# A change to a kernel

A Trainium2 kernel in raw Bass. Each change is traced through the code before it is run; then its result is given, and at the end why.

## The inputs

From the reference program:

~~~python
D_MODEL = 1024
BATCH = 1
SEQ = 1024
DEPTH = 2
DEC_BATCH = 8
DEC_SEQ = 16
PAST_LEN = 1024
CHUNK = 64
N_MIXERS = 2
N_ATT_LAYERS = (DEPTH + 1) // 2
N_MLP_LAYERS = DEPTH // 2
N_HEADS = 8
QK_NOPE_DIM = 128
QK_ROPE_DIM = 64
V_HEAD_DIM = 128
Q_LORA_RANK = 384
KV_LORA_RANK = 256
ROPE_THETA = 10000.0
Q_BLOCK = 128
SGU_CHUNK = 128
SGU_WIDTH = D_MODEL
SGU_GROUPS = 8
SGU_GROUP_DIM = SGU_WIDTH // SGU_GROUPS
D_FF = 4 * D_MODEL
EPS = 1e-6
kernel_name = 'hybrid_mla_chunkmlp_streaming_step'
_drawn_inputs = setup_inputs
def setup_inputs(seed: int = 0) -> dict:
    key = jax.random.key(seed)
    ks = iter(jax.random.split(key, 48))
    def nrm(shape, scale):
        return jax.random.normal(next(ks), shape, jnp.float32) * scale
    def gain(shape):
        return 1.0 + nrm(shape, 0.05)
    NA, NB = N_ATT_LAYERS, N_MLP_LAYERS
    return {
        'x_prompt': nrm((BATCH, SEQ, D_MODEL), 1.0),
        'x_sample': nrm((DEC_BATCH, DEC_SEQ, D_MODEL), 1.0),
        'cache_ckv': nrm((NA, DEC_BATCH, PAST_LEN, KV_LORA_RANK), 1.0),
        'cache_kpe': nrm((NA, DEC_BATCH, PAST_LEN, QK_ROPE_DIM), 1.0),
        'c_prompt': nrm((BATCH, D_MODEL), 1.0),
        'c_sample': nrm((DEC_BATCH, D_MODEL), 1.0),
        'ada_w': nrm((DEPTH, D_MODEL, 6 * D_MODEL), 0.5 * D_MODEL ** -0.5),
        'ada_b': nrm((DEPTH, 6 * D_MODEL), 0.02),
        'norm1_g': gain((DEPTH, D_MODEL)),
        'norm2_g': gain((DEPTH, D_MODEL)),
        'ffn_w1': nrm((DEPTH, D_MODEL, D_FF), D_MODEL ** -0.5),
        'ffn_w2': nrm((DEPTH, D_FF, D_MODEL), D_FF ** -0.5),
        'mla_w_in': nrm((NA, D_MODEL, Q_LORA_RANK + KV_LORA_RANK + QK_ROPE_DIM), D_MODEL ** -0.5),
        'mla_g_qa': gain((NA, Q_LORA_RANK)),
        'mla_g_kva': gain((NA, KV_LORA_RANK)),
        'mla_w_q_up': nrm((NA, Q_LORA_RANK, N_HEADS * (QK_NOPE_DIM + QK_ROPE_DIM)), Q_LORA_RANK ** -0.5),
        'mla_w_uk': nrm((NA, KV_LORA_RANK, N_HEADS, QK_NOPE_DIM), KV_LORA_RANK ** -0.5),
        'mla_w_uv': nrm((NA, KV_LORA_RANK, N_HEADS, V_HEAD_DIM), KV_LORA_RANK ** -0.5),
        'mla_g_qn': gain((NA, QK_NOPE_DIM)),
        'mla_g_qr': gain((NA, QK_ROPE_DIM)),
        'mla_g_kn': gain((NA, QK_NOPE_DIM)),
        'mla_g_kr': gain((NA, QK_ROPE_DIM)),
        'mla_w_o': nrm((NA, N_HEADS * V_HEAD_DIM, D_MODEL), (N_HEADS * V_HEAD_DIM) ** -0.5),
        'cm_w_in': nrm((NB, D_MODEL, 2 * SGU_WIDTH), D_MODEL ** -0.5),
        'cm_g_v': gain((NB, SGU_WIDTH)),
        'cm_w_s': nrm((NB, SGU_GROUPS, SGU_CHUNK, SGU_CHUNK), SGU_CHUNK ** -0.5),
        'cm_b_s': gain((NB, SGU_GROUPS, SGU_CHUNK)),
        'cm_w_o': nrm((NB, SGU_WIDTH, D_MODEL), SGU_WIDTH ** -0.5),
    }
def setup_inputs(seed=0):
    import zlib
    import numpy as np
    out = dict(_drawn_inputs(seed))
    spreads = {}
    factors = {'cache_ckv': 3.66,
     'cache_kpe': 6.95,
     'mla_g_qa': 8.0,
     'mla_g_qn': 8.0,
     'mla_g_qr': 8.0,
     'mla_g_kn': 8.0,
     'cm_b_s': 5.901}
    for name, (base, spread) in spreads.items():
        noise = np.random.default_rng([zlib.crc32(name.encode()), seed]).standard_normal(out[name].shape)
        drawn = base * np.exp(spread * noise) if base else spread * noise
        out[name] = __import__('jax').numpy.asarray(drawn.astype(out[name].dtype))
    for name, factor in factors.items():
        out[name] = (out[name] * factor).astype(out[name].dtype)
    return out
~~~

## The kernel

This version passes the check below. Parts that the changes do not touch are left out, as marked.

~~~python
from contextlib import ExitStack
import numpy as np
import concourse.bass as bass
from concourse import mybir
F32 = mybir.dt.float32
F32R = mybir.dt.float32r
BF16 = mybir.dt.bfloat16
ALU = mybir.AluOpType
ACT = mybir.ActivationFunctionType
AX = mybir.AxisListType
P = 128
D = 1024
KT = D // P
SEQ = 1024
NB = 8
TS = 16
TT = SEQ // P + 1
NTOK = TT * P
SAMPLE = TT - 1
# ... lines 20 to 45 left out
    def sem(self, name):
        sem = self.nc.alloc_semaphore(f"{self.name}_{name}")
        Phase.semaphores.append(sem)
        return sem
    def sems(self, name, n):
        return [self.sem(f"{name}{i}") for i in range(n)]
class Steps:
    def __init__(self, eng, sem):
        self.eng, self.sem, self.n, self.base = eng, sem, 0, 0
    def then(self, ins):
        self.n += 1
        ins.then_inc(self.sem, 1)
    def done(self):
        self.eng.wait_ge(self.sem, self.base + self.n)
    def run(self, ins):
        self.then(ins)
        self.done()
# ... lines 63 to 66 left out
def f(ap):
    return ap.bitcast(F32)
# ... lines 69 to 98 left out
    rows = io["mod"][layer].rearrange("b (s j n) -> s j b n", j=4, n=n)
# ... lines 100 to 144 left out
        mod_tab_in, mod_w_used, mod_step = ph.sem("mod_tab_in"), ph.sem("mod_w_used"), ph.sem("mod_step")
# ... lines 146 to 158 left out
        stored = ph.sems("stored", 2)
# ... lines 160 to 452 left out
def prompt_attention_phase(nc, psum, io, ident, c_silu, cqT, ckvT, krT):
    PAIRS = H // 2
# ... lines 455 to 466 left out
    before = [sum(len(c) for c in chunks[:n]) for n in range(N + 1)]
    C = before[N]
    assert C % 2 == 0
    with Phase(nc, "patt") as ph:
# ... lines 471 to 507 left out
        s_ready = ph.sem("s_ready")
# ... lines 509 to 516 left out
        stored = ph.sems("stored", 2)
        gg_ready = ph.sem("gg_ready")
        mod_w_in, mod_tab_in = ph.sem("mod_w_in"), ph.sem("mod_tab_in")
        mod_w_used = ph.sem("mod_w_used")
# ... lines 521 to 525 left out
        with nc.Block() as block:
# ... lines 527 to 534 left out
                def load_mod_w(p, i):
                    sp.wait_ge(mod_w_used, p * 4 + (i + 1))
                    sp.dma_start(mod_w[:], io["ada_w_att"][p * 2 + i // 2, i % 2]).then_inc(mod_w_in, 16)
# ... lines 538 to 671 left out
            def _(dve):
                def tile(p, t, step):
# ... lines 674 to 676 left out
                    for j in range(2):
# ... lines 678 to 680 left out
                        last = dve.scalar_tensor_tensor(q_tok[:, s, j, :], q[:, 0:DN], rs[:, s, j:j + 1], gg[:],
# ... lines 682 to 879 left out
        q_ready, sq_ready, ss_ready, r_ready = ph.sem("q_ready"), ph.sem("sq_ready"), ph.sem("ss_ready"), ph.sem("r_ready")
# ... lines 881 to 883 left out
        lat_f_ready, wide_ready, s_raw, done = ph.sem("lat_f_ready"), ph.sem("wide_ready"), ph.sem("s_raw"), ph.sem("done")
# ... lines 885 to 1031 left out
def sample_attention_phase(nc, psum, io, ident, wuk, qe, qrT, s_new):
    T = PAST // P
    CW = 384
    LAST = D - 2 * CW
    KEYS = PAST + TS
    PT, SB = 7, 6
    with Phase(nc, "satt") as ph:
# ... lines 1039 to 1065 left out
        sq_ready = ph.sem("sq_ready")
# ... lines 1067 to 1070 left out
        s_ready = ph.sem("s_ready")
# ... lines 1072 to 1080 left out
        out_raw, out_ready, stored = ph.sem("out_raw"), ph.sem("out_ready"), ph.sem("stored")
# ... lines 1082 to 1092 left out
        with nc.Block() as block:
# ... lines 1094 to 1295 left out
            def _(pe):
# ... lines 1297 to 1328 left out
                def after(b, slot):
# ... lines 1330 to 1376 left out
SF = 2
SLABS = FT // SF
GT = 3
GN = NTOK // GT
# ... lines 1381 to 1387 stand in the diff
PAIRS = TT // 2
FIRST, SECOND = (0, 1, 2, 6), (3, 4, 5, 7)
A11, A12, A22, A21, S1, S2, S4 = range(7)
S3 = A21
B11, B21, B22, T1, T2, B12, T4 = range(7)
T3 = B12
P2, P3, P4, P7, P1, P6, P5 = range(7)
FACTORS = {P1: (A11, B11), P2: (A12, B21), P3: (S4, B22), P4: (A22, T4), P5: (S1, T1), P6: (S2, T2), P7: (S3, T3)}
JOBS = (P1, P6, P2, P3, P7, P4, P5)
READ, EVICTED = JOBS[0::2], JOBS[1::2]
N_READ, N_EVICT, N_JOBS = 4 * PAIRS + 2, 3 * PAIRS, 7 * PAIRS + 2
# ... lines 1399 to 1411 stand in the diff
    if t == SAMPLE:
        return PAIRS
    return (FIRST if t in FIRST else SECOND).index(t)
class Half:
    def __init__(self, nc, ph, layer):
        def sb(name, kb, shape, dt=F32):
            return place(nc, f"half{layer}_{name}", kb, shape, dt)
        self.layer = layer
# ... lines 1420 to 1434 left out
        self.acc = sb("acc", w, [P, PAIRS, 7, 512])
        self.acc8 = sb("acc8", w + 56, [P, D])
        def both(name, kb, shape):
            return sb(f"{name}_raw", kb, shape), sb(f"{name}_lo", kb, shape, F32R)
        s_raw, s_lo = both("s012", 206, [P, 3, 7, P])
# ... lines 1440 to 1442 left out
        self.s_raw = [s_raw[:, j] for j in range(3)] + [s3_raw[:], s8_raw[:]]
        self.s_lo = [s_lo[:, j] for j in range(3)] + [s3_lo[:], s8_lo[:]]
        self.s_hi = [sb(f"s_hi{j}", kb, [P, 7 if j < PAIRS else 3, P], F32R)
                     for j, kb in enumerate((136, 139.5, 174, 154, 144.5))]
        self.w1_raw, self.w1_lo = zip(*(both(f"w1_{i}", 146 + 4 * i, [P, KT, P]) for i in range(SF)))
        self.w1_hi = [sb(f"w1_hi{i}", 162 + 4 * i, [P, KT, P], F32R) for i in range(SF)]
        self.w2_raw, self.w2_lo = both("w2", 178, [P, 7, 512])
        self.w2_hi = sb("w2_hi", 192, [P, 7, 512], F32R)
        self.upd = [sb(f"upd{i}", kb, [P, 512]) for i, kb in enumerate((170, 172))]
        self.gates = [sb("gate_prompt", 184, [P, D]), sb("gate_sample", 198, [P, D])]
        self.makes_mod = layer == 0
# ... lines 1454 to 1456 left out
        def sem(name):
            return ph.sem(f"{name}{layer}")
        def sems(name, n):
            return ph.sems(f"{name}{layer}_", n)
# ... lines 1461 to 1464 left out
        self.gated, self.x_ready, self.x_stored = sem("gated"), sem("x_ready"), sems("x_stored", 2)
# ... lines 1466 to 1469 left out
        self.w1_in, self.w2_in, self.gates_in = sems("w1_in", SF), sem("w2_in"), sem("gates_in")
        self.w1_hi_ready, self.w1_ready = sem("w1_hi_ready"), sem("w1_ready")
        self.t_ready, self.w2_hi_ready, self.w2_ready = sem("t_ready"), sem("w2_hi_ready"), sem("w2_ready")
        self.hid_ready, self.relu_ready = sem("hid_ready"), sem("relu_ready")
# ... lines 1474 to 1481 stand in the diff
    def hidden_parts(self, u):
        i, n = u % 2, u // 2
        if n < 2:
            return [self.s012[:, :, ((A11, A21), (A12, A22))[i][n], :]]
        s3 = self.s_raw[3]
        return [s3[:, A11:A21 + 1:A21 - A11, :] if i == 0 else s3[:, A12:A22 + 1, :], self.s_raw[PAIRS][:, i, :]]
    def rows(self, t):
        if t == SAMPLE:
            return self.acc8[:]
        c = 0 if t in FIRST else 2
        return self.acc[:, pair_of(t), c:c + 2, :].rearrange("p a n -> p (a n)")
# ... lines 1493 to 1518 left out
        def sem(name):
            return ph.sem(f"gate_{name}")
# ... lines 1521 to 1539 left out
def w_slot(n):
# ... lines 1541 to 1550 left out
def mlp_stages(nc, psum, io, ident, c_silu):
    layer_io = ((io["x"], io["x_mid"]), (io["x_mid"], io["y"]))
    mixT = io["mixT"].rearrange("k p n -> p k n")
    mod_psum = psum[:, MOD_BANK, 0:FFN_N]
    LAST = SLABS - 1
    with Phase(nc, "mlp") as ph, nc.Block() as block:
        first, second, g = Half(nc, ph, 0), Half(nc, ph, 1), Gate(nc, ph)
        power_set = ph.sem("power_set")
        @block.sync
        def _(sp):
# ... lines 1561 to 1581 left out
            def load_w2(a, s):
                for i, slots in enumerate(((B11, B12), (B21, B22))):
                    for half in range(2):
                        sp.dma_start(a.w2_raw[:, slots[half], :],
                                     io["w2"][a.layer, s * SF + i, :, half * 512:half * 512 + 512]).then_inc(a.w2_in, 16)
            def load_mod_w(a, s, q):
                sp.dma_start(a.mod_w[:], io["ada_w_ffn"][s, q // 2, :, (q % 2) * MQ:(q % 2 + 1) * MQ, :]
# ... lines 1589 to 1601 stand in the diff
# ... lines 1602 to 1625 left out
            def next_w1(a, s):
                sp.wait_ge(a.hid_ready, s * U + U)
                for i in range(SF):
                    load_w1(a, s + 1, i)
# ... lines 1630 to 1638 left out
            def load_w(n):
                half, k = n // KT, n % KT
                if w_before(n) >= 0:
                    sp.wait_ge(g.w_ready, w_before(n) + 1)
                sp.dma_start(g.raw[w_slot(n)][:], io["cm_w_in"][k, :, (1 - half) * D:(2 - half) * D]
                             ).then_inc(g.raw_in[w_slot(n)], 16)
# ... lines 1645 to 1666 left out
# ... lines 1667 to 1694 stand in the diff
            load_w(6)
            load_w(7)
# ... lines 1697 to 1708 left out
            for b in range(NB):
                rows = slice(b * TS, (b + 1) * TS)
# ... lines 1711 to 1753 left out
# ... lines 1754 to 1761 stand in the diff
        def _(act):
# ... lines 1763 to 1785 left out
            def split_w1(a, s, i):
                act.wait_ge(a.w1_in[i], s * 16 + 16)
                act.activation(a.w1_hi[i][:], a.w1_raw[i][:], ACT.Copy).then_inc(a.w1_hi_ready, 1)
# ... lines 1789 to 1794 left out
            def relu(a, s, u):
                act.wait_ge(a.hid_ready, s * U + (u + 1))
                h = psum[:, H_BANK + u % H_BANKS, 0:GN].rearrange("p (g n) -> p g n", n=P)
                g0 = 0
                for x in a.hidden_parts(u):
                    g1 = g0 + (x.shape[1] if len(x.shape) == 3 else 1)
                    last = act.activation(x, h[:, g0:g1, :] if len(x.shape) == 3 else h[:, g0, :], ACT.Relu)
                    g0 = g1
                last.then_inc(a.relu_ready, 1)
            def split_s(a, s, j):
                act.wait_ge(a.sum_ready if j < 3 else a.sum3_ready, s + 1)
                act.activation(a.s_hi[j][:], a.s_raw[j], ACT.Copy).then_inc(a.s_hi_ready, 1)
            def evict(a, s, j, first):
                for m, product in enumerate(EVICTED):
                    n = 7 * j + JOBS.index(product)
                    act.wait_ge(a.f_ready, s * N_JOBS + (n + 1))
                    if first:
                        out = a.acc[:, j, product, :]
# ... lines 1813 to 1819 stand in the diff
            def out_evicts(a, s, first):
                evict(a, s, 0, first)
                if first:
                    act.wait_ge(a.x_stored[1], 16 * (TT // 2))
# ... lines 1824 to 1830 left out
            def hidden(a, s):
                relu(a, s, 0)
                relu(a, s, 1)
                split_w2(a, s)
                relu(a, s, 2)
                split_w2_sums(a, s)
                relu(a, s, 3)
                inner(a, s)
# ... lines 1839 to 1846 left out
            def plain_slab(a, s):
                relu(a, s, 0)
                relu(a, s, 1)
                split_w2(a, s)
# ... lines 1851 to 1859 stand in the diff
                    act.activation(a.s_hi[j][:, 0:n], a.s_raw[j][:, 0:n], ACT.Copy).then_inc(a.s_hi_ready, 1)
                if s < LAST:
                    for i in range(SF):
# ... lines 1863 to 1950 left out
            for n in range(5, KT):
# ... lines 1952 to 1958 stand in the diff
# ... lines 1959 to 2006 left out
        def _(pool):
# ... lines 2008 to 2021 left out
            def add(a, s, n):
                part = a.acc[:, n // 3, EVICTED[n % 3], :]
                pool.wait_ge(a.evicted, s * N_EVICT + (n + 1))
                pool.wait_ge(a.added, s * N_EVICT + (n + 1) - N_EVICT)
                pool.tensor_tensor(part, part, a.upd[n % UPDS][:], ALU.add).then_inc(a.added, 1)
            def sums_3(a, s):
# ... lines 2028 to 2062 stand in the diff
            pool.memset(g.power, -0.5).then_inc(power_set, 1)
# ... lines 2064 to 2069 left out
            with pool.Fori(1, FAST) as s:
                sums_3(first, s)
# ... lines 2072 to 2085 stand in the diff
            pool.memset(g.ws[64:, 0, :, 0:64], 0.0).then_inc(g.ws_ready, 1)
# ... lines 2087 to 2096 left out
            for t in range(TT):
                rms(second, step, t)
            sums_3(second, 0)
            with pool.Fori(1, FAST) as s:
                sums_3(second, s)
# ... lines 2102 to 2109 stand in the diff
                return t.rearrange("p (a n) -> p a n", a=2)
            def split_wo(a, k):
                dve.wait_ge(a.wo_hi_ready, k + 1)
                dve.tensor_tensor(a.w_lo[:, k, :], a.w_raw[k % len(a.w_raw)][:], f(a.w_hi[:, k, :]), ALU.subtract
# ... lines 2114 to 2132 left out
            def norm(a, t):
# ... lines 2134 to 2141 left out
                dve.tensor_tensor(h, h, a.shift_t[:], ALU.add).then_inc(a.h_ready, 1)
            def split_hT(a, t):
                for half in range(2):
                    dve.wait_ge(a.hT_hi_ready, 2 * t + half + 1)
# ... lines 2146 to 2155 stand in the diff
                    dve.wait_ge(a.t_ready, s + 1)
                dve.tensor_tensor(a.w2_lo[:, slots, :], a.w2_raw[:, slots, :], f(a.w2_hi[:, slots, :]), ALU.subtract
                                  ).then_inc(a.w2_ready, 1)
            def w2_sums(a, s, step):
# ... lines 2160 to 2164 left out
                dve.tensor_tensor(w[:, T4, :], w[:, B21, :], w[:, T2, :], ALU.subtract).then_inc(a.t_ready, 1)
            def square(a, s, u):
                dve.wait_ge(a.relu_ready, s * U + (2 + u + 1))
# ... lines 2168 to 2191 stand in the diff
                    else:
                        dve.wait_ge(a.read, s * N_READ + (4 * j + m + 1 - N_READ))
                        dve.tensor_tensor(acc, acc, bank, ALU.add).then_inc(a.read, 1)
# ... lines 2195 to 2229 stand in the diff
                dve.wait_ge(a.mod_w_used, s * 4 + 4)
                dve.wait_ge(a.mod_tab_in, s * 16 + 16)
                dve.wait_ge(a.mod_stored, s * 64 + 64)
                mod_finish(dve, step, a.mod[:], mod_psum, a.mod_tab[:, BIAS, :], a.mod_tab).then_inc(a.mod_ready, 1)
            def steps(a, s):
                step = Steps(dve, a.dve_step)
# ... lines 2236 to 2296 stand in the diff
                        update(a, slot - 1)
# ... lines 2298 to 2309 left out
                step = steps(a, 0)
                w2_sums(a, 0, step)
# ... lines 2312 to 2317 stand in the diff
                inner(a, 0, step)
                outputs(a, 0, True)
            def gate_norm(t):
# ... lines 2321 to 2328 left out
                scale, shift = (g.first_scale, g.first_shift) if t < 2 else (g.scale_t, g.shift_t)
# ... lines 2330 to 2352 left out
            def gated(t):
                dve.wait_ge(g.mix_raw, t + 1)
                dve.wait_ge(g.z_ready, z_done(t, 3))
                for i in range(G):
                    u = g.z[:, t % 2, i * P:(i + 1) * P]
                    last = dve.scalar_tensor_tensor(u, psum[:, 6 + i // 4, (i % 4) * P:(i % 4 + 1) * P],
# ... lines 2359 to 2365 left out
            with dve.Fori(1, FAST) as s:
# ... lines 2367 to 2376 stand in the diff
                    split_w(v // 2 - 1)
# ... lines 2378 to 2381 left out
                if v == 14:
# ... lines 2383 to 2388 stand in the diff
            gate_hT(1)
# ... lines 2390 to 2413 left out
            with dve.Fori(1, FAST) as s:
# ... lines 2415 to 2424 stand in the diff
# ... lines 2425 to 2431 left out
            def product(a, t):
# ... lines 2433 to 2437 left out
            def transposes(a, t):
# ... lines 2439 to 2441 left out
                for k in range(KT):
                    mm = pe.transpose(psum[:, k // 4, (k % 4) * P:(k % 4 + 1) * P],
# ... lines 2444 to 2453 stand in the diff
                             a.hT[0][:, k, n * GN:(n + 1) * GN], a.hT[1][:, k, n * GN:(n + 1) * GN],
                             k == 0, k == KT - 1)
                mm.then_inc(a.hid_ready, 1)
            def mod_part(a, s, q):
                pe.wait_ge(a.mod_w_in, s * 64 + 16 * (q + 1))
                if q == 0:
                    pe.wait_ge(a.mod_ready, s + 1)
                mod_products(pe, mod_psum, c_silu, a.mod_w, q * MQ, MQ, FFN_N, q == 0, q == 3
                             ).then_inc(a.mod_w_used, 1)
            def product_of(a, bank, j, s_slot, w_slot, first, last):
                return mm3(pe, psum[:, bank, :], a.s_hi[j][:, s_slot, :], a.s_lo[j][:, s_slot, :],
                           a.w2_hi[:, w_slot, :], a.w2_lo[:, w_slot, :], first, last)
            def free_bank(a, s, n):
                j, place = n // 7, n % 7
                if place % 2:
# ... lines 2469 to 2499 stand in the diff
                t, half = ORDER[s - FAST][v // 2], v % 2
                j = pair_of(t)
                if v == 0:
                    pe.wait_ge(a.w2_ready, s * 2 + 2)
# ... lines 2504 to 2525 stand in the diff
# ... lines 2526 to 2536 left out
                hidden(a, 0, 3)
                pe.wait_ge(a.hT_ready, 2 * TT)
# ... lines 2539 to 2545 stand in the diff
# ... lines 2546 to 2553 left out
            def gate_product(t, n):
                part = n // 2
# ... lines 2556 to 2588 left out
# ... lines 2589 to 2603 stand in the diff
# ... lines 2604 to 2636 left out
def build_program(nc, io):
    Phase.semaphores = []
    with ExitStack() as ctx:
        psum = ctx.enter_context(nc.psum_tensor("psum", [P, 8, 512], F32))
        ident = ctx.enter_context(nc.sbuf_tensor("ident", [P, P], F32))
# ... lines 2642 to 2675 left out
    def rows(w):
        return w.reshape(-1, P, w.shape[-1])
    ada_w = a("ada_w")
    def steps(w, n):
        return w.reshape(2, HK, P, -1, 4 * n).transpose(3, 0, 2, 1, 4)
# ... lines 2681 to 2722 left out
    half = DR // 2
# ... lines 2724 to 2754 left out
~~~

## The check

Each version is built for the chip and then run in the instruction-level simulator with its race detector on. The run must end, and the outputs must be finite and agree with the reference within bounds. A version can fail by a data race, a semaphore race, a deadlock, NaN or inf, wrong values, a read of memory that it has not written, or a refusal by the build. The simulator fills memory that was never written with NaN and refuses most reads of bytes that still belong to an earlier tile.

## Change 1, to the kernel above

~~~diff
--- before.py
+++ after.py
@@ -1381,7 +1381,7 @@
 U = SF * GT
 V = 2 * TT
 F_BANKS, UPDS = 4, 2
-RING = (2, 3, 4, 5, 0)
+BANKS = (2, 3, 4, 5, 0, 6, 7) * 3 + (2, 3, 4, 5, 0, 2, 3, 4, 5)
 H_BANK, F_BANK, MOD_BANK, H_BANKS = 6, 2, 1, 2
 N_TAB = 3
 CHUNKS = (2, 3, 0, 1)
@@ -1399,13 +1399,14 @@
 PLAIN = 2
 FAST = SLABS - PLAIN
 N_S = PAIRS + 1
-SUMS_T, SUMS_S, SUMS_S3 = 3, 3, 4
+SUMS_T, SUMS_S, SUMS_S3 = 3, 2, 4
 N_STEPS = SUMS_T + SUMS_S
 ADDED = FAST * N_EVICT
+JOINS = 6
 MQ = 2
 ORDER = ([t for pair in zip(FIRST, SECOND) for t in pair] + [SAMPLE], list(range(TT)))
-def bank_of(n):
-    return RING[n % len(RING)]
+def bank_before(n):
+    return max((m for m in range(n) if BANKS[m] == BANKS[n]), default=-1)
 def plain_bank(n):
     return F_BANK + n % F_BANKS
 def pair_of(t):
@@ -1474,8 +1475,8 @@
         self.sq_ready, self.sum_ready, self.sum3_ready = sem("sq_ready"), sem("sum_ready"), sem("sum3_ready")
         self.s_hi_ready, self.s_ready, self.f_ready = sem("s_hi_ready"), sem("s_ready"), sem("f_ready")
         self.read, self.evicted, self.dve_step = sem("read"), sem("evicted"), sem("dve_step")
-        self.joined, self.merged = sem("joined"), sem("merged")
-        self.upd_ready, self.added, self.stored = sem("upd_ready"), sem("added"), sems("stored", 3)
+        self.joined, self.scaled = sem("joined"), sem("scaled")
+        self.out_ready, self.added, self.stored = sem("out_ready"), sem("added"), sems("stored", 3)
         if self.makes_mod:
             self.mod_w_in, self.mod_tab_in, self.mod_w_used = sem("mod_w_in"), sem("mod_tab_in"), sem("mod_w_used")
             self.mod_ready, self.mod_stored, self.mod_step = sem("mod_ready"), sem("mod_stored"), sem("mod_step")
@@ -1589,13 +1590,13 @@
                              ).then_inc(a.mod_w_in, 16)
             def load_mod_tab(a, s):
                 sp.dma_start(a.mod_tab[:], mod_tables(io["ada_tab_ffn"][s], FFN_N)).then_inc(a.mod_tab_in, 16)
-            def later_mod_w(a, s):
-                for q in range(1, 4):
-                    sp.wait_ge(a.mod_w_used, s * 4 + q)
-                    load_mod_w(a, s, q)
-            def next_mod(a, s):
+            def later_mod_w(a, s, q):
+                sp.wait_ge(a.mod_w_used, s * 4 + q)
+                load_mod_w(a, s, q)
+            def next_mod_w(a, s):
                 sp.wait_ge(a.mod_w_used, s * 4 + 4)
                 load_mod_w(a, s + 1, 0)
+            def next_mod_tab(a, s):
                 store_mod(a, s)
                 load_mod_tab(a, s + 1)
             def store_mod(a, s):
@@ -1667,28 +1668,33 @@
             load_mod_w(a, 0, 0)
             load_mod_tab(a, 0)
             with sp.Fori(0, FAST) as s:
+                later_mod_w(a, s, 1)
+                later_mod_w(a, s, 2)
                 next_w1(a, s)
-                later_mod_w(a, s)
-                next_mod(a, s)
+                later_mod_w(a, s, 3)
+                next_mod_w(a, s)
                 next_w2(a, s)
+                next_mod_tab(a, s)
+            later_mod_w(a, FAST, 1)
+            later_mod_w(a, FAST, 2)
+            next_w1(a, FAST)
             load_gates(a)
-            next_w1(a, FAST)
-            later_mod_w(a, FAST)
-            next_mod(a, FAST)
+            later_mod_w(a, FAST, 3)
+            next_mod_w(a, FAST)
             plain_w2(a, FAST)
+            next_mod_tab(a, FAST)
+            later_mod_w(a, LAST, 1)
+            later_mod_w(a, LAST, 2)
             sp.wait_ge(a.hid_ready, U * SLABS)
             load_w(0)
             load_w(1)
             load_table(sp, g.first_scale, io["mod"], 1, SCALE1, 0, g.first_tab_in)
             load_table(sp, g.first_shift, io["mod"], 1, SHIFT1, 0, g.first_tab_in)
-            for n in (2, 3):
-                load_w(n)
-                sp.wait_ge(a.mod_w_used, LAST * 4 + n - 1)
-                load_mod_w(a, LAST, n - 1)
+            load_w(2)
+            load_w(3)
+            later_mod_w(a, LAST, 3)
             load_gate_x(0)
             load_gate_x(1)
-            sp.wait_ge(a.mod_w_used, LAST * 4 + 3)
-            load_mod_w(a, LAST, 3)
             load_w(4)
             load_w(5)
             store_mod(a, LAST)
@@ -1754,8 +1760,8 @@
             with sp.Fori(0, FAST) as s:
                 next_w1(a, s)
                 next_w2(a, s)
+            next_w1(a, FAST)
             load_gates(a)
-            next_w1(a, FAST)
             plain_w2(a, FAST)
             wait_stored(sp, a)
         @block.scalar
@@ -1813,7 +1819,7 @@
                     else:
                         act.wait_ge(a.added, s * N_EVICT + (3 * j + m + 1 - UPDS))
                         out = a.upd[(3 * j + m) % UPDS][:]
-                    act.activation(out, psum[:, bank_of(n), :], ACT.Copy).then_inc(a.evicted, 1)
+                    act.activation(out, psum[:, BANKS[n], :], ACT.Copy).then_inc(a.evicted, 1)
             def split_next_w1(a, s, i):
                 act.wait_ge(a.hid_ready, s * U + U)
                 split_w1(a, s + 1, i)
@@ -1851,9 +1857,9 @@
                 act.activation(a.w2_hi[:, B12, :], a.w2_raw[:, B12, :], ACT.Copy).then_inc(a.w2_hi_ready, 1)
                 relu(a, s, 2)
                 relu(a, s, 3)
-                relu(a, s, 4)
                 for j in range(N_S):
                     if j == 3:
+                        relu(a, s, 4)
                         relu(a, s, 5)
                     n = A21 + 1 if j < PAIRS else 2
                     act.wait_ge(a.sq_ready, s * U + (4 if j < 3 else U))
@@ -1952,7 +1958,7 @@
                 split_w(n)
             act.wait_ge(g.ss_ready, 2)
             gate_hT(0)
-            act.wait_ge(first.added, ADDED + V * PLAIN)
+            act.wait_ge(first.out_ready, V * PLAIN + 1)
             gate_hT(1)
             wait_stored(act, first)
             for n in range(8, 12):
@@ -2028,35 +2034,41 @@
                 x, x8 = a.s_raw[3], a.s_raw[PAIRS]
                 step = Steps(pool, a.pool_step)
                 step.base = TT + s * SUMS_S3
+                pool.wait_ge(a.sq_ready, s * U + U - 1)
+                step.then(pool.tensor_tensor(x[:, S3, :], x[:, A21, :], x[:, A11, :], ALU.subtract))
+                step.done()
                 pool.wait_ge(a.sq_ready, s * U + U)
-                step.run(pool.tensor_tensor(x[:, S1, :], x[:, A21, :], x[:, A22, :], ALU.add))
-                step.then(pool.tensor_tensor(x[:, S3, :], x[:, A21, :], x[:, A11, :], ALU.subtract))
+                step.run(pool.tensor_tensor(x[:, S2, :], x[:, S3, :], x[:, A22, :], ALU.add))
                 step.then(pool.tensor_tensor(x8[:, 2, :], x8[:, 0, :], x8[:, 1, :], ALU.add))
-                step.run(pool.tensor_tensor(x[:, S2, :], x[:, S1, :], x[:, A11, :], ALU.subtract))
+                step.run(pool.tensor_tensor(x[:, S1, :], x[:, S2, :], x[:, A11, :], ALU.add))
                 pool.tensor_tensor(x[:, S4, :], x[:, A12, :], x[:, S2, :], ALU.subtract).then_inc(a.sum3_ready, 1)
             def join(a):
                 pool.wait_ge(a.added, ADDED)
                 pool.wait_ge(a.read, FAST * N_READ)
                 for j in range(PAIRS):
-                    for n, (out, x) in enumerate(((P2, P1), (P6, P1), (P4, P7), (P4, P6))):
-                        if n == 3:
-                            pool.wait_ge(a.joined, 4 * j + 3)
-                        pool.tensor_tensor(a.acc[:, j, out, :], a.acc[:, j, out, :], a.acc[:, j, x, :], ALU.add
-                                           ).then_inc(a.joined, 1)
-            def plain_add(a, n):
-                v = n % V
-                part = a.rows(ORDER[n // V][v // 2])[:, (v % 2) * 512:(v % 2) * 512 + 512]
-                pool.wait_ge(a.upd_ready, n + 1)
-                if n < V:
-                    pool.wait_ge(a.merged, v // 4 + 1)
+                    c = a.acc[:, j]
+                    pool.tensor_tensor(c[:, P6, :], c[:, P6, :], c[:, P1, :], ALU.add).then_inc(a.joined, 1)
+                    pool.tensor_tensor(c[:, P2, :], c[:, P2, :], c[:, P1, :], ALU.add).then_inc(a.joined, 1)
+                    pool.wait_ge(a.joined, JOINS * j + 1)
+                    pool.tensor_tensor(c[:, P5, :], c[:, P5, :], c[:, P6, :], ALU.add).then_inc(a.joined, 1)
+                    pool.tensor_tensor(c[:, P4, :], c[:, P4, :], c[:, P7, :], ALU.add).then_inc(a.joined, 1)
+                    pool.wait_ge(a.joined, JOINS * j + 4)
+                    rest = c[:, P3:P7 + 1:P7 - P3, :]
+                    pool.tensor_tensor(rest, rest, c[:, P5:P5 + 1, :].to_broadcast([P, 2, 512]), ALU.add
+                                       ).then_inc(a.joined, 1)
+                    pool.tensor_tensor(c[:, P4, :], c[:, P4, :], c[:, P6, :], ALU.add).then_inc(a.joined, 1)
+            def scale(a, t):
+                if t == 0:
+                    pool.wait_ge(a.gates_in, 16 * (1 + NB))
+                pool.wait_ge(a.out_ready, V + 2 * t + 2)
+                pool.tensor_tensor(a.rows(t), a.rows(t), a.gates[0][:], ALU.mult).then_inc(a.scaled, 1)
+            def store(a, t):
+                if t < SAMPLE:
+                    pool.wait_ge(a.scaled, t + 1)
                 else:
-                    pool.wait_ge(a.added, ADDED + V)
-                pool.tensor_tensor(part, part, a.upd[n % UPDS][:], ALU.add).then_inc(a.added, 1)
-                if n // V == PLAIN - 1 and v % 2 == 1:
-                    t = v // 2
-                    pool.wait_ge(a.added, ADDED + n + 1)
-                    pool.wait_ge(a.x_stored[t % 2], 16 * ((TT + 1 - t % 2) // 2))
-                    pool.dma_start(layer_io[a.layer][1][t], a.rows(t), accum_op=ALU.add).then_inc(a.stored[min(t, 2)], 16)
+                    pool.wait_ge(a.out_ready, PLAIN * V + 1)
+                pool.wait_ge(a.x_stored[t % 2], 16 * ((TT + 1 - t % 2) // 2))
+                pool.dma_start(layer_io[a.layer][1][t], a.rows(t), accum_op=ALU.add).then_inc(a.stored[min(t, 2)], 16)
             for a in (first, second):
                 pool.sem_inc(a.added, N_EVICT)
                 pool.memset(a.power, -0.5).then_inc(power_set, 1)
@@ -2072,14 +2084,14 @@
                 for n in range(N_EVICT):
                     add(first, s, n)
             join(first)
-            for v in range(V * (PLAIN - 1)):
-                plain_add(first, v)
-            for v in range(V):
-                plain_add(first, V * (PLAIN - 1) + v)
-                if v == 11:
+            for t in range(SAMPLE):
+                scale(first, t)
+                store(first, t)
+                if t == 5:
                     rms(g, gate_step, 0)
-                if v == 13:
+                if t == 6:
                     rms(g, gate_step, 1)
+            store(first, SAMPLE)
             pool.memset(g.ws[:, 1], 0.0).then_inc(g.ws_zero, 1)
             pool.wait_ge(g.ws_in, 16)
             pool.wait_ge(g.ws_zero, 1)
@@ -2102,8 +2114,10 @@
                 for n in range(N_EVICT):
                     add(second, s, n)
             join(second)
-            for v in range(V * PLAIN):
-                plain_add(second, v)
+            for t in range(SAMPLE):
+                scale(second, t)
+                store(second, t)
+            store(second, SAMPLE)
         @block.vector
         def _(dve):
             def halves(t):
@@ -2146,10 +2160,11 @@
                     part = (slice(None), slice(4 * half, 4 * half + 4), tokens(t))
                     dve.tensor_tensor(a.hT[1][part], psum[:, half, :].rearrange("p (k n) -> p k n", k=4),
                                       f(a.hT[0][part]), ALU.subtract).then_inc(a.hT_ready, 1)
+            def split_w1_part(a, s, i, k0, k1):
+                dve.wait_ge(a.w1_hi_ready, s * SF + (i + 1))
+                return dve.tensor_tensor(a.w1_lo[i][:, k0:k1], a.w1_raw[i][:, k0:k1], f(a.w1_hi[i][:, k0:k1]), ALU.subtract)
             def split_w1(a, s, i):
-                dve.wait_ge(a.w1_hi_ready, s * SF + (i + 1))
-                dve.tensor_tensor(a.w1_lo[i][:], a.w1_raw[i][:], f(a.w1_hi[i][:]), ALU.subtract
-                                  ).then_inc(a.w1_ready, 1)
+                split_w1_part(a, s, i, 0, KT).then_inc(a.w1_ready, 1)
             def split_w2(a, s, n, slots, sums=True):
                 dve.wait_ge(a.w2_hi_ready, s * 2 + (n + 1))
                 if sums:
@@ -2168,24 +2183,27 @@
                 for x in a.hidden_parts(u):
                     last = dve.tensor_tensor(x, x, x, ALU.mult)
                 last.then_inc(a.sq_ready, 1)
-            def sums_012(a, s, step):
+            def sums_012(a, s, step, part):
                 def x(slot):
                     return a.s012[:, :, slot, :]
-                dve.wait_ge(a.sq_ready, s * U + 4)
-                step.run(dve.tensor_tensor(x(S1), x(A21), x(A22), ALU.add))
-                step.then(dve.tensor_tensor(x(S3), x(A21), x(A11), ALU.subtract))
-                step.run(dve.tensor_tensor(x(S2), x(S1), x(A11), ALU.subtract))
-                dve.tensor_tensor(x(S4), x(A12), x(S2), ALU.subtract).then_inc(a.sum_ready, 1)
+                dve.wait_ge(a.sq_ready, s * U + (3 + part))
+                if part == 0:
+                    step.then(dve.tensor_tensor(x(S3), x(A21), x(A11), ALU.subtract))
+                else:
+                    step.done()
+                    step.run(dve.tensor_tensor(x(S2), x(S3), x(A22), ALU.add))
+                    dve.tensor_tensor(x(S1), x(S2), x(A11), ALU.add)
+                    dve.tensor_tensor(x(S4), x(A12), x(S2), ALU.subtract).then_inc(a.sum_ready, 1)
+            def split_s_part(a, s, j, n0, n1):
+                dve.wait_ge(a.s_hi_ready, s * N_S + (j + 1))
+                return dve.tensor_tensor(a.s_lo[j][:, n0:n1], a.s_raw[j][:, n0:n1], f(a.s_hi[j][:, n0:n1]), ALU.subtract)
             def split_s(a, s, j, n=7):
-                n = n if j < PAIRS else (3 if n == 7 else 2)
-                dve.wait_ge(a.s_hi_ready, s * N_S + (j + 1))
-                dve.tensor_tensor(a.s_lo[j][:, 0:n], a.s_raw[j][:, 0:n], f(a.s_hi[j][:, 0:n]), ALU.subtract
-                                  ).then_inc(a.s_ready, 1)
+                split_s_part(a, s, j, 0, n).then_inc(a.s_ready, 1)
             def read(a, s, j, first, places=range(4)):
                 for m in places:
                     product = READ[m]
                     n = 7 * j + JOBS.index(product)
-                    acc, bank = a.acc[:, j, product, :], psum[:, bank_of(n), :]
+                    acc, bank = a.acc[:, j, product, :], psum[:, BANKS[n], :]
                     dve.wait_ge(a.f_ready, s * N_JOBS + (n + 1))
                     if first:
                         dve.tensor_copy(acc, bank).then_inc(a.read, 1)
@@ -2195,35 +2213,29 @@
             def read_8(a, s, first):
                 for half in range(2):
                     n = 7 * PAIRS + half
-                    acc, bank = a.acc8[:, half * 512:half * 512 + 512], psum[:, bank_of(n), :]
+                    acc, bank = a.acc8[:, half * 512:half * 512 + 512], psum[:, BANKS[n], :]
                     dve.wait_ge(a.f_ready, s * N_JOBS + (n + 1))
                     if first:
                         dve.tensor_copy(acc, bank).then_inc(a.read, 1)
                     else:
                         dve.wait_ge(a.read, s * N_READ + (4 * PAIRS + half + 1 - N_READ))
                         dve.tensor_tensor(acc, acc, bank, ALU.add).then_inc(a.read, 1)
-            def merge(a, step, j):
-                if j == 0:
-                    dve.wait_ge(a.gates_in, 16 * (1 + NB))
-                    dve.wait_ge(a.read, FAST * N_READ)
-                acc = a.acc8[:] if j == PAIRS else a.acc[:, j, 0:4, :].rearrange("p (t a) n -> p t (a n)", t=2)
-                if j < PAIRS:
-                    dve.wait_ge(a.joined, 4 * j + 4)
-                    step.run(dve.tensor_tensor(a.acc[:, j, P5, :], a.acc[:, j, P5, :], a.acc[:, j, P6, :], ALU.add))
-                    rest = a.acc[:, j, P3:P7 + 1:P7 - P3, :]
-                    step.run(dve.tensor_tensor(rest, rest, a.acc[:, j, P5:P5 + 1, :].to_broadcast([P, 2, 512]), ALU.add))
-                    gate = a.gates[0][:].unsqueeze(1).to_broadcast([P, 2, D])
-                else:
-                    gate = a.gates[1][:]
-                dve.tensor_tensor(acc, acc, gate, ALU.mult).then_inc(a.merged, 1)
             def output(a, s, v):
                 n = (s - FAST) * V + v
                 t, half = ORDER[s - FAST][v // 2], v % 2
                 dve.wait_ge(a.f_ready, FAST * N_JOBS + n + 1)
-                dve.wait_ge(a.added, ADDED + max(n - UPDS + 1, 0))
-                dve.tensor_tensor(a.upd[n % UPDS][:], psum[:, plain_bank(n), :],
-                                  a.gates[int(t == SAMPLE)][:, half * 512:half * 512 + 512], ALU.mult
-                                  ).then_inc(a.upd_ready, 1)
+                if s == LAST:
+                    dve.wait_ge(a.out_ready, V)
+                elif t == SAMPLE:
+                    dve.wait_ge(a.read, FAST * N_READ)
+                else:
+                    dve.wait_ge(a.joined, JOINS * (pair_of(t) + 1))
+                part = a.rows(t)[:, half * 512:half * 512 + 512]
+                dve.tensor_tensor(part, part, psum[:, plain_bank(n), :], ALU.add).then_inc(a.out_ready, 1)
+            def scale_8(a):
+                dve.wait_ge(a.gates_in, 16 * (1 + NB))
+                dve.wait_ge(a.out_ready, PLAIN * V)
+                dve.tensor_tensor(a.acc8[:], a.acc8[:], a.gates[1][:], ALU.mult).then_inc(a.out_ready, 1)
             def finish_mod(a, s):
                 step = Steps(dve, a.mod_step)
                 step.base = s * 2
@@ -2236,61 +2248,64 @@
                 step.base = s * N_STEPS
                 return step
             def hidden(a, s, step):
+                split_w1(a, s, 1)
                 square(a, s, 0)
                 square(a, s, 1)
                 w2_sums(a, s, step)
                 split_w2(a, s, 0, slice(0, T1))
                 square(a, s, 2)
+                sums_012(a, s, step, 0)
                 split_w2(a, s, 1, slice(T1, 7))
                 square(a, s, 3)
                 inner(a, s, step)
             def inner(a, s, step):
-                sums_012(a, s, step)
+                sums_012(a, s, step, 1)
                 for j in range(3):
                     split_s(a, s, j)
                 square(a, s, 4)
                 square(a, s, 5)
             def outputs(a, s, first):
-                read(a, s, 0, first, range(3))
-                split_s(a, s, 3)
-                read(a, s, 0, first, range(3, 4))
+                read(a, s, 0, first)
                 read(a, s, 1, first, range(2))
-                split_s(a, s, PAIRS)
+                split_s_part(a, s, 3, 0, 4)
                 read(a, s, 1, first, range(2, 4))
-                read(a, s, 2, first, range(1))
-                split_w1(a, s + 1, 0)
-                read(a, s, 2, first, range(1, 4))
-                split_w1(a, s + 1, 1)
-                read(a, s, 3, first)
+                split_s_part(a, s, 3, 4, 7).then_inc(a.s_ready, 1)
+                read(a, s, 2, first, range(2))
+                split_s(a, s, PAIRS, 3)
+                read(a, s, 2, first, range(2, 4))
+                split_w1_part(a, s + 1, 0, 0, KT // 2)
+                read(a, s, 3, first, range(2))
+                split_w1_part(a, s + 1, 0, KT // 2, KT).then_inc(a.w1_ready, 1)
+                read(a, s, 3, first, range(2, 4))
                 read_8(a, s, first)
                 if a.makes_mod:
                     finish_mod(a, s)
-            def plain_hidden(a, s, between):
+            def plain_hidden(a, s):
+                split_w1(a, s, 1)
                 square(a, s, 0)
                 square(a, s, 1)
                 split_w2(a, s, 0, slice(0, T1), False)
                 split_w2(a, s, 1, slice(B12, B12 + 1), False)
                 square(a, s, 2)
-                between(0)
                 square(a, s, 3)
-                between(1)
                 for j in range(3):
                     split_s(a, s, j, 4)
                 square(a, s, 4)
                 square(a, s, 5)
-                for j in range(3, N_S):
-                    split_s(a, s, j, 4)
-            def merging_slab(a, s):
-                step = steps(a, FAST)
-                plain_hidden(a, s, lambda j: merge(a, step, j))
+            def last_splits(a, s, v):
+                if v == 1:
+                    split_s(a, s, 3, 4)
+                if v == 3:
+                    split_s(a, s, PAIRS, 2)
+            def joining_slab(a, s):
+                plain_hidden(a, s)
                 for v in range(V):
                     output(a, s, v)
-                    if v in (1, 5, 9):
-                        merge(a, step, 2 + v // 4)
-                    if v in (10, 12):
-                        split_w1(a, s + 1, (v - 10) // 2)
-                    if a.makes_mod and v == 14:
-                        finish_mod(a, s)
+                    last_splits(a, s, v)
+                    if v == 12:
+                        split_w1(a, s + 1, 0)
+                if a.makes_mod:
+                    finish_mod(a, s)
             def project_steps(a, start):
                 for slot in range(start, TT):
                     if slot >= 1:
@@ -2312,6 +2327,7 @@
                 split_w2(a, 0, 0, slice(0, T1))
                 square(a, 0, 1)
                 square(a, 0, 2)
+                sums_012(a, 0, step, 0)
                 split_hT(a, SAMPLE)
                 split_w2(a, 0, 1, slice(T1, 7))
                 square(a, 0, 3)
@@ -2367,10 +2383,11 @@
                 step = steps(first, s)
                 hidden(first, s, step)
                 outputs(first, s, False)
-            merging_slab(first, FAST)
-            plain_hidden(first, LAST, lambda n: None)
+            joining_slab(first, FAST)
+            plain_hidden(first, LAST)
             for v in range(V):
                 output(first, LAST, v)
+                last_splits(first, LAST, v)
                 if v in (1, 3):
                     split_w(v // 2)
                 if v in (6, 8):
@@ -2383,6 +2400,7 @@
                     finish_mod(first, LAST)
                 if v == 16:
                     gate_norm(1)
+            scale_8(first)
             gate_hT(0)
             split_w(6)
             split_w(7)
@@ -2415,10 +2433,12 @@
                 step = steps(a, s)
                 hidden(a, s, step)
                 outputs(a, s, False)
-            merging_slab(a, FAST)
-            plain_hidden(a, LAST, lambda n: None)
+            joining_slab(a, FAST)
+            plain_hidden(a, LAST)
             for v in range(V):
                 output(a, LAST, v)
+                last_splits(a, LAST, v)
+            scale_8(a)
         @block.tensor
         def _(pe):
             def product_half(a, t, half):
@@ -2444,10 +2464,14 @@
                                       a.h[:, t % 2, k * P:(k + 1) * P], ident[:])
                     if k % 4 == 3:
                         mm.then_inc(a.hT_raw, 1)
-            def hidden(a, s, u):
+            def hidden(a, s, u, after=False):
                 i, n = u % 2, u // 2
                 if n == 0:
                     pe.wait_ge(a.w1_ready, s * SF + (i + 1))
+                if after and u == 0:
+                    pe.wait_ge(a.evicted, s * N_EVICT - 3)
+                if after and u == 1:
+                    pe.wait_ge(a.read, s * N_READ - 6)
                 pe.wait_ge(a.relu_ready, s * U + (u + 1))
                 for k in range(KT):
                     mm = mm3(pe, psum[:, H_BANK + u % H_BANKS, 0:GN], a.w1_hi[i][:, k, :], a.w1_lo[i][:, k, :],
@@ -2469,31 +2493,30 @@
                     pe.wait_ge(a.evicted, s * N_EVICT + (3 * j + place // 2 + 1))
                 else:
                     pe.wait_ge(a.read, s * N_READ + (4 * j + place // 2 + 1))
-            def seven(a, s, j):
-                if a.makes_mod:
-                    mod_part(a, s, j)
+            def seven(a, s, j, parts):
+                if a.makes_mod and j in parts:
+                    mod_part(a, s, parts.index(j) + 4 - len(parts))
                 pe.wait_ge(a.s_ready, s * N_S + (j + 1))
                 for place, product in enumerate(JOBS):
                     n = 7 * j + place
-                    if n >= len(RING):
-                        free_bank(a, s, n - len(RING))
+                    if bank_before(n) >= 0:
+                        free_bank(a, s, bank_before(n))
+                    elif BANKS[n] == H_BANK:
+                        pe.wait_ge(a.relu_ready, s * U + (U + H_BANKS))
                     s_slot, w_slot = FACTORS[product]
-                    product_of(a, bank_of(n), j, s_slot, w_slot, True, True).then_inc(a.f_ready, 1)
+                    product_of(a, BANKS[n], j, s_slot, w_slot, True, True).then_inc(a.f_ready, 1)
             def eighth(a, s):
                 pe.wait_ge(a.s_ready, s * N_S + N_S)
                 for half, terms in enumerate((((0, B11), (1, B21)), ((2, B22), (0, T3)))):
                     n = 7 * PAIRS + half
-                    free_bank(a, s, n - len(RING))
+                    free_bank(a, s, bank_before(n))
                     for i, (s_slot, w_slot) in enumerate(terms):
-                        mm = product_of(a, bank_of(n), PAIRS, s_slot, w_slot, i == 0, i == 1)
+                        mm = product_of(a, BANKS[n], PAIRS, s_slot, w_slot, i == 0, i == 1)
                     mm.then_inc(a.f_ready, 1)
-            def outputs(a, s, first):
+            def outputs(a, s, parts):
                 pe.wait_ge(a.w2_ready, s * 2 + 2)
-                if not first:
-                    pe.wait_ge(a.evicted, s * N_EVICT)
-                    pe.wait_ge(a.read, s * N_READ)
                 for j in range(PAIRS):
-                    seven(a, s, j)
+                    seven(a, s, j, parts)
                 eighth(a, s)
             def output(a, s, v):
                 n = (s - FAST) * V + v
@@ -2504,22 +2527,27 @@
                 if n == 0:
                     pe.wait_ge(a.evicted, FAST * N_EVICT)
                     pe.wait_ge(a.read, FAST * N_READ)
-                if a.makes_mod and v in (2, 5, 8, 11):
-                    mod_part(a, s, (v - 2) // 3)
+                if a.makes_mod and v in (4, 12):
+                    mod_part(a, s, 2 + v // 12)
                 pe.wait_ge(a.s_ready, s * N_S + (3 if j < 3 else N_S))
                 if n >= F_BANKS:
-                    pe.wait_ge(a.upd_ready, n - F_BANKS + 1)
+                    pe.wait_ge(a.out_ready, n - F_BANKS + 1)
                 s_slots = (0, 1) if t == SAMPLE or t in FIRST else (A21, A22)
                 for i, w_slot in enumerate(((B11, B21), (B12, B22))[half]):
                     mm = product_of(a, plain_bank(n), j, s_slots[i], w_slot, i == 0, i == 1)
                 mm.then_inc(a.f_ready, 1)
+            def all_hidden(a, s, after):
+                for u in range(U):
+                    if a.makes_mod and u in (2, 4):
+                        mod_part(a, s, u // 2 - 1)
+                    hidden(a, s, u, after)
             def slab(a, s):
-                for u in range(U):
-                    hidden(a, s, u)
-                outputs(a, s, False)
+                all_hidden(a, s, True)
+                pe.wait_ge(a.evicted, s * N_EVICT)
+                pe.wait_ge(a.read, s * N_READ)
+                outputs(a, s, (1, 3))
             def plain_slab(a, s):
-                for u in range(U):
-                    hidden(a, s, u)
+                all_hidden(a, s, s == FAST)
                 for v in range(V):
                     output(a, s, v)
             def project_steps(a, start):
@@ -2539,7 +2567,7 @@
                 hidden(a, 0, 4)
                 hidden(a, 0, 5)
                 pe.wait_ge(a.gated, TT)
-                outputs(a, 0, True)
+                outputs(a, 0, (0, 1, 2, 3))
             def gate_T(t):
                 pe.wait_ge(g.h_ready, t + 1)
                 if t >= 1:
@@ -2589,15 +2617,14 @@
             with pe.Fori(1, FAST) as s:
                 slab(first, s)
             plain_slab(first, FAST)
-            for u in range(U):
-                hidden(first, LAST, u)
+            all_hidden(first, LAST, False)
             for v in range(V):
                 output(first, LAST, v)
                 if v == 16:
                     pe.wait_ge(first.mod_ready, SLABS + 1)
                     gate_T(0)
             gate_T(1)
-            pe.wait_ge(first.upd_ready, V * PLAIN)
+            pe.wait_ge(first.out_ready, V * PLAIN)
             pe.wait_ge(first.mod_ready, SLABS + 1)
             gate_product(0, 0)
             gate_product(1, 0)
~~~

### Trace

1. Hunks in order.
- Constants: `RING` becomes `BANKS`, `SUMS_S` goes 3 to 2, `JOINS = 6` is new, and `bank_before` is new.
- Semaphores: `merged` and `upd_ready` give way to `scaled` and `out_ready`.
- SP: the `mod_w`, `mod_tab`, w1 and gate loads are reordered.
- ACT: evictions use `BANKS`, `relu(4)` moves later in plain slabs, and the gate stage waits on `out_ready`.
- Pool: `sums_3` is reordered, `join` grows, and `scale`/`store` replace `plain_add`.
- DVE: w1 and s splits move or are halved, `sums_012` has two parts, `output` adds into `acc`, and `scale_8` is new.
- PE: mod parts move into the hidden loop, and banks 6 and 7 join the output banks.

2. Bank table. PAIRS = 4, so N_JOBS = 30, and `BANKS` has 21 + 9 = 30 entries. Jobs 21..29 use 2,3,4,5,0,2,3,4,5.
- Job 7 (bank 2) frees job 0 through `read` >= 18s+1. Job 12 (bank 6) frees job 5 through `evicted` >= 12s+3.
- Job 21 frees 14; job 26 frees 21; jobs 28 and 29 free 23 and 24. No reuse distance is below the old five.
- Does job 5 overwrite a hidden result in bank 6? It has no earlier job, so `elif BANKS[n] == H_BANK` waits for `relu_ready` >= 6s+8. `square` waits s*U+2+u+1, so relu 5 gives exactly 6s+8. Job 6 follows on the PE queue, covering bank 7.

3. Banks 6 and 7 into the next slab. The last users are job 19 (j=2, place 5, `evicted` 9 of 12) and job 20 (place 6, `read` 12 of 18). The waits `s * N_EVICT - 3` and `s * N_READ - 6` are 9 and 12 at s=1. Hidden 0 writes bank 6 and hidden 1 bank 7, after their respective waits. `slab` then waits for every read and eviction before outputs. Plain outputs use banks 2..5 only, so `after` False in LAST closes.

4. Mod parts. Slab 0 runs q=0..3 at j=0..3. Fast slabs run q=0,1 at u=2,4, then j=1 gives 0+4-2=2 and j=3 gives 3. Plain slabs run v=4 as 2 and v=12 as 3.
- SP, slab 0: loads q=1 after used 1 and q=2 after used 2, then w1 of slab 1 (hid_ready is already 6), then q=3 after used 3. PE needs no w1 of slab 1 before j=3, so there is no cycle.
- SP, middle slab: q=0 was loaded by the previous `next_mod_w`. Its `mod_ready` wait is met by the previous `finish_mod`, which sits before DVE's `hidden`. The table load after `next_w2` is needed only by the next `finish_mod`.
- LAST: q=1,2 are loaded before the `hid_ready` wait. q=3 is requested after used 3 (v=4) and needed at v=12. Any `w_ready` wait in `load_w(2)` or `load_w(3)` concerns earlier splits; DVE does the first four by v=8.

5. In-place sums. `S3 = A21`, so is A21 destroyed before S1 uses it? It now gives S3=A21-A11, S2=S3+A22, S1=S2+A11=A21+A22, and S4=A12-S2. These are the same values up to rounding.
- Part 0 waits three squares; u=0 and u=2 supply A11 and A21. Part 1 waits four and calls `step.done()`. Steps are 3+1+1 = 5 = N_STEPS.
- S1 has no increment, but S4 follows it and increments `sum_ready`. The Trainium skill gives VectorE a strict FIFO queue but warns that same-engine read-after-write needs a semaphore. S4 reads S2, which `run` waited for, and DVE's later read of S1 follows `s_hi_ready`, which ACT raises after `sum_ready`. `square` likewise puts its increment on the last of several instructions.
- Pool waits five squares: u=4 writes A11 and A21 of pair 3. Its steps are S3, S2, x8, S1 = 4 = `SUMS_S3`. S1's read of S2 follows a `run`.

6. Splits. In `outputs`, j=3 splits 0:4 then 4:7 with one increment, and the eighth splits 3. Fast-slab w1[0] is split in halves with one increment; w1[1] is split first in `hidden(s+1)`. PE u=0 needs only w1[0], and ACT's next w1 copy needs only loads and `hid_ready`. FAST takes w1[0] from the preceding outputs, and LAST from v=12. All counts stay two per slab.
- Plain slab: ACT copies j=0..2 after four squares, then runs relu 4 and 5. DVE splits those three, then squares 4 and 5, so neither blocks the other. PE first needs N_S splits at v=12; DVE supplies them at v=1 and 3.

7. Slab 0 reads. Formerly `read(1, ...)` followed `split_s(3)`; now two j=1 reads precede it. ACT waits `x_stored[1]` after evicting j=0. Did that wait protect `acc` pair 1 for DVE too, through `s_hi_ready`? The placement of x and the rest of `out_evicts` are left out. `s_hi[3]` at 154 may equally be the reason for the wait. This stays open, with no printed overlap proving a race.

8. Join. Per pair there are six increments. P6+=P1 is waited at 6j+1 before P5+=P6. At 6j+4, P5 and P4+=P7 are finished, so writing P7 and adding P6 to P4 are ordered. `rest` is slots 1 and 3, and the broadcast P5 is an SBUF operand of two matching 512-wide rows. The sums equal those of the old join plus merge. `added` starts at 12 and gains 12(FAST-1), exactly ADDED.

9. Outputs. FAST waits 6(pair+1) joins, or all reads for SAMPLE. LAST waits `out_ready` 18, so each read-modify-write of `acc` is ordered after the earlier one. PE reuses a plain bank after `out_ready` n-3. Scaling the total by the gate after all additions equals scaling each part.
- `scale(0)` waits 20, when LAST v=0,1 are done; `scale(7)` waits 34, when v=15 is done. `scale_8` waits 36 and makes 37; SAMPLE's store waits 37. Each other store waits `scaled` t+1 and the x store. The DMA only reads `acc` in SBUF.

10. Gate tiles. `gate_prompt` 184..188 covers w2_raw slots T1,T2; `gate_sample` 198..202 covers the same slots of w2_hi. Plain splits touch B11,B21,B22,B12, so they do not cover the gates. Moving `load_gates` later delays only consumers that wait `gates_in`.

11. Hand-off to the gate stage. ACT waits 37, covering `gates[1]` and all PSUM reads; `upd` has no plain-slab users left. Pool's `scale(7)` may still read `gates[0]`. Gate buffer placements are left out, so no overlap is established. PE waits 36 before `gate_product`, covering banks 2..5. Pool's rms 0 and 1 follow t=5 and 6, needing v=11 and 13, before DVE's `gate_norm(1)` at v=16; no cycle appears.

12. Weighing: no printed line yields a certain fault. Remaining possibilities are a data race on the slab 0 j=1 reads and on `gates[0]` at hand-off, both dependent on unseen placement. The riskiest visible new access is banks 6 and 7 shared with hidden results, closed by `relu_ready` >= 6s+8 and the 9 and 12 waits. The forecast is a pass.

Verdict before the run: it passes the check (chance of passing: 73 in 100).

### Result

The version passed the check. It also gave the right result on a Trainium2 chip.

## Why change 1 passed

A near version failed with a data race:

~~~text
RaceCondition: Single-core race (core 0)
READ(half0_s3_raw_6488) without proper synchronization with prior op WRITE(half0_s3_raw_6488) which is Pool instruction #398, but this READ is only synchronized with Pool instructions through #397.
Prior Instruction I-8293 :  PL TensorTensor wait:S[mlp_sq_ready0]>=5 out=[dt.float32@half0_s3_raw_6488_set+384:[[896, 128], [1, 128]]] in=[dt.float32@half0_s3_raw_6488_set+384:[[896, 128], [1, 128]], dt.float32@half0_s3_raw_6488_set:[[896, 128], [1, 128]]] op=AluOpType.subtract  update:S[mlp_pool_step0]++1
[cut]
~~~

From that version to this one:

~~~diff
--- before.py
+++ after.py
@@ -2037,4 +2037,5 @@
                 pool.wait_ge(a.sq_ready, s * U + U - 1)
                 step.then(pool.tensor_tensor(x[:, S3, :], x[:, A21, :], x[:, A11, :], ALU.subtract))
+                step.done()
                 pool.wait_ge(a.sq_ready, s * U + U)
                 step.run(pool.tensor_tensor(x[:, S2, :], x[:, S3, :], x[:, A22, :], ALU.add))
@@ -2190,4 +2191,5 @@
                     step.then(dve.tensor_tensor(x(S3), x(A21), x(A11), ALU.subtract))
                 else:
+                    step.done()
                     step.run(dve.tensor_tensor(x(S2), x(S3), x(A22), ALU.add))
                     dve.tensor_tensor(x(S1), x(S2), x(A11), ALU.add)
~~~

The easiest place to break is the reordered sums. In the kernel before the change S2 read S1, which a `step.run` had waited for, and S3 was read by no later sum. Now S2 reads S3, which is issued with `step.then`: that increments the step semaphore but does not wait. On Pool the added `step.done()` waits for it before `x[:, S3, :]` is read.

The near version lacked that line. The message names the Pool subtract with `wait:S[mlp_sq_ready0]>=5`, updating `mlp_pool_step0`, as write #398, and says the read is ordered only through #397. The reader is likely the next Pool add, `step.run(pool.tensor_tensor(x[:, S2, :], x[:, S3, :], ...))`; its instruction is cut off. The wait on `sq_ready` between them orders squares, not that write. The deciding rule comes from the message: program order on Pool does not complete an earlier write.

The same line opens part 1 of `sums_012`. The message does not name that DVE pair, and a version lacking only that wait was not run. The Trainium skill (VectorE page) says the DRAIN does not make a same-engine read-after-write safe, though one intervening DVE op removed the stale read it measured. `square(a, s, 3)` stands between here.

Banks 6 and 7 hold through `relu_ready` 6s+8 and the 9 and 12 waits.

The trace in hindsight. The forecast was right. Step 5 decided most of it: it saw that S3 overwrites A21, checked the algebra and counts, and named `step.done()` on DVE. For Pool it gave the order, the 4 steps and the wait before S1 reads S2, but not the `step.done()` between S3 and S2, the pair whose write the near version's message names. Step 7 (slab 0 reads of pair 1) and step 11 (`gates[0]` at hand-off) rested on left-out placements; the run reported no race at either. Step 4 took "DVE does the first four by v=8" partly from a left-out body.

To carry over. When in-place sums are reordered so that a different intermediate becomes an input, check on each engine that the instruction writing it is waited for (`run` or `done`) before the new reader, since a wait on another semaphore in between, such as Pool's on `sq_ready` here, does not cover it unless the increment it waits for follows that write.
